# A change to a kernel

A Trainium2 kernel in raw Bass. Each change is traced through the code before it is run; then its result is given, and at the end why.

## The inputs

From the reference program:

~~~python
D_MODEL = 1024
BATCH = 1
SEQ = 1024
DEPTH = 1
HEAD_DIM = 64
N_HEADS_A = 8
N_HEADS_B = 8
N_HEADS = N_HEADS_A + N_HEADS_B
D_MIX = N_HEADS * HEAD_DIM
D_A = N_HEADS_A * HEAD_DIM
D_B = N_HEADS_B * HEAD_DIM
KV_RANK_A = 128
N_KV_A = 2
R_A = N_HEADS_A // N_KV_A
N_IDX_HEADS = 8
IDX_DIM = 64
TOPK_A = 256
N_KV_B = 2
R_B = N_HEADS_B // N_KV_B
D_KV_B = N_KV_B * HEAD_DIM
CMP_BLOCK = 32
CMP_STRIDE = 16
SLC_BLOCK = 64
N_SLC = 16
WINDOW = 512
N_BUCKETS = 32
MAX_DISTANCE = 1024
Q_BLOCK_A = 128
Q_BLOCK_B = 64
EPS = 1e-6
NEG_INF = -1e30
FORCE_BONUS = 1e4
ATTN_SCALE = HEAD_DIM ** -0.5
IDX_SCALE = IDX_DIM ** -0.5
IDX_W_SCALE = N_IDX_HEADS ** -0.5
PROJ_SIZES = (
    D_A, KV_RANK_A, N_IDX_HEADS * IDX_DIM, IDX_DIM, N_IDX_HEADS, D_A,
    D_B, D_KV_B, D_KV_B, D_KV_B, D_KV_B, D_KV_B, D_KV_B, N_HEADS_B * 3, D_B,
)
D_IN = sum(PROJ_SIZES)
PROJ_SPLITS = tuple(int(v) for v in np.cumsum(PROJ_SIZES)[:-1])
kernel_name = 'hybrid_dsa_nsa_parallel_heads'
def setup_inputs(seed: int = 0) -> dict:
    key = jax.random.key(seed)
    ks = jax.random.split(key, 24)
    f32 = jnp.float32
    def nrm(k, shape, scale):
        return jax.random.normal(k, shape, f32) * scale
    def gain(k, shape):
        return 1.0 + 0.01 * jax.random.normal(k, shape, f32)
    return {
        'x': nrm(ks[0], (BATCH, SEQ, D_MODEL), 1.0),
        'rel_bias': nrm(ks[1], (N_BUCKETS, N_HEADS), 0.5),
        'norm_g': gain(ks[2], (DEPTH, D_MODEL)),
        'w_in': nrm(ks[3], (DEPTH, D_MODEL, D_IN), D_MODEL ** -0.5),
        'b_gate_b': nrm(ks[4], (DEPTH, N_HEADS_B * 3), 0.1),
        'kv_norm_a': gain(ks[5], (DEPTH, KV_RANK_A)),
        'w_kv_up_a': nrm(ks[6], (DEPTH, KV_RANK_A, 2 * N_KV_A * HEAD_DIM), KV_RANK_A ** -0.5),
        'q_norm_a': gain(ks[7], (DEPTH, HEAD_DIM)),
        'k_norm_a': gain(ks[8], (DEPTH, HEAD_DIM)),
        'q_norm_b': gain(ks[9], (DEPTH, HEAD_DIM)),
        'k_norm_cmp': gain(ks[10], (DEPTH, HEAD_DIM)),
        'k_norm_slc': gain(ks[11], (DEPTH, HEAD_DIM)),
        'k_norm_win': gain(ks[12], (DEPTH, HEAD_DIM)),
        'cmp_pos_k': nrm(ks[13], (DEPTH, CMP_BLOCK, HEAD_DIM), 0.2),
        'cmp_pos_v': nrm(ks[14], (DEPTH, CMP_BLOCK, HEAD_DIM), 0.2),
        'w_cmp_k1': nrm(ks[15], (DEPTH, CMP_BLOCK * HEAD_DIM, HEAD_DIM), (CMP_BLOCK * HEAD_DIM) ** -0.5),
        'w_cmp_k2': nrm(ks[16], (DEPTH, HEAD_DIM, HEAD_DIM), HEAD_DIM ** -0.5),
        'w_cmp_v1': nrm(ks[17], (DEPTH, CMP_BLOCK * HEAD_DIM, HEAD_DIM), (CMP_BLOCK * HEAD_DIM) ** -0.5),
        'w_cmp_v2': nrm(ks[18], (DEPTH, HEAD_DIM, HEAD_DIM), HEAD_DIM ** -0.5),
        'w_out': nrm(ks[19], (DEPTH, D_MIX, D_MODEL), D_MIX ** -0.5),
    }
def setup_inputs(seed=0):
    import zlib
    import numpy as np
    out = dict(_drawn_inputs(seed))
    spreads = {}
    factors = {'norm_g': 8.0,
     'b_gate_b': 8.0,
     'kv_norm_a': 8.0,
     'q_norm_a': 8.0,
     'k_norm_a': 8.0,
     'q_norm_b': 8.0,
     'k_norm_cmp': 28.185,
     'k_norm_slc': 8.0,
     'k_norm_win': 8.0,
     'cmp_pos_k': 8.0,
     'cmp_pos_v': 6.607}
    for name, (base, spread) in spreads.items():
        noise = np.random.default_rng([zlib.crc32(name.encode()), seed]).standard_normal(out[name].shape)
        drawn = base * np.exp(spread * noise) if base else spread * noise
        out[name] = __import__('jax').numpy.asarray(drawn.astype(out[name].dtype))
    for name, factor in factors.items():
        out[name] = (out[name] * factor).astype(out[name].dtype)
    return out
~~~

## The kernel

This version passes the check below. Parts that the changes do not touch are left out, as marked.

~~~python
import math
from contextlib import ExitStack
import numpy as np
import concourse.bass as bass
from concourse import mybir
F32 = mybir.dt.float32
F32R = mybir.dt.float32r
BF16 = mybir.dt.bfloat16
I32 = mybir.dt.int32
ALU = mybir.AluOpType
ACT = mybir.ActivationFunctionType
AX = mybir.AxisListType
P = 128
D = 1024
L = 1024
NT = L // P
KT = D // P
HD = 64
NH = 8
NG = 2
TOPK = 256
T_SEL = TOPK // P
SEL_TILES = range(T_SEL, NT)
N_SEL = NT - T_SEL
WIN = 512
WB = WIN // P
CMP_BLOCK, CMP_STRIDE = 32, 16
N_C = (L - CMP_BLOCK) // CMP_STRIDE + 1
N_BUCKETS, MAX_DISTANCE = 32, 1024
EPS = 1e-6
NEG = -1e30
BANK = 512
CW = 256
C_QA, C_CKV, C_QI, C_KI, C_WI, C_ZA = 0, 512, 640, 1152, 1216, 1224
C_QB, C_KC, C_KS, C_GB, C_ZB, C_END = 1736, 2248, 2504, 3016, 3040, 3552
LINE = L + P - 1
REP = 32
CM = 2 * 63
CLINE = CMP_STRIDE * CM
CY = N_C + (NT - 1) * (P // CMP_STRIDE)
SEL_W = [P * (i + 1) for i in SEL_TILES]
SEL_OFF = [sum(SEL_W[:n]) for n in range(N_SEL + 1)]
SEL_TOT = SEL_OFF[-1]
N_BITS = 31
def t5_bucket(dist):
    n = np.maximum(dist, 0)
    exact = N_BUCKETS // 2
    nf = np.maximum(n, 1).astype(np.float32)
    log_b = exact + (np.log(nf / np.float32(exact)) / np.float32(math.log(MAX_DISTANCE / exact))
                     * np.float32(N_BUCKETS - exact)).astype(np.int32)
    return np.where(n < exact, n, np.minimum(log_b, N_BUCKETS - 1))
def one_hot(dist):
    out = np.zeros((N_BUCKETS + 1, dist.size), np.float32)
    row = np.where(dist < 0, N_BUCKETS, t5_bucket(dist))
    out[row, np.arange(dist.size)] = 1.0
    return out
def shape_constants():
# ... lines 58 to 61 left out
    return {
# ... lines 63 to 65 left out
        "c_bits": np.tile((2.0 ** np.arange(N_BITS - 1, -1, -1, dtype=np.float32))[None], (P, 1)),
        "c_bitsi": np.tile((1 << np.arange(N_BITS - 1, -1, -1)).astype(np.int32)[None], (P, 1)),
# ... lines 68 to 70 left out
def hybrid_layer(nc, x, rel_bias, norm_g, w_in, b_gate_b, kv_norm_a, w_kv_up_a, q_norm_a, k_norm_a, q_norm_b,
# ... lines 72 to 74 left out
    with ctx:
        def sb(name, shape, dt=F32):
            return ctx.enter_context(nc.sbuf_tensor(name, shape, dt))
        def sem(name):
            return ctx.enter_context(nc.semaphore(name))
        line_dram = nc.dram_tensor("line_dram", (2 * NH, REP, LINE), F32, kind="Internal").ap()
        z_dram = nc.dram_tensor("z_dram", (NT, P, D), F32, kind="Internal").ap()
        cline_dram = nc.dram_tensor("cline_dram", (NH, CLINE), F32, kind="Internal").ap()
        def overlay(n, *names):
            views = []
            for name in names[:-1]:
                with nc.sbuf_tensor(name, [P, n], F32) as view:
                    views.append(view)
            return views + [sb(names[-1], [P, n])]
        o_ht, = overlay(8192, "ht_hi")
        hT_hi = o_ht[:, :].rearrange("p (k t) -> p k t", k=KT)
        q_st = o_ht[:, 0:2048].rearrange("p (b part h t) -> p b part h t", b=2, part=2, h=NH // NG)
        o_raw, o_parts, o_strip = overlay(8192, "w_raw", "w_parts", "strip")
        wraw, wbuf = (o[:, :].rearrange("p (b part k c) -> p b part k c", b=2, part=2, k=KT) for o in (o_raw, o_parts))
        strip = o_strip[:, :].rearrange("p (h x) -> p h x", h=NH)
        o_x, o_lo, o_z = overlay(8192, "x_in", "ht_lo", "z")
        x_in, z = (o[:, :].rearrange("p (t c) -> p t c", t=NT) for o in (o_x, o_z))
        hT_lo = o_lo[:, :].rearrange("p (t k c) -> p t k c", t=NT, k=KT)
        o_keys, r_qk = overlay(14336, "keys", "r_qk")
        qa = r_qk[:, 0:4096].rearrange("p (t c) -> p t c", t=NT)
        qb = r_qk[:, 6144:10240].rearrange("p (t c) -> p t c", t=NT)
        kaT, ksT, kwT = (o_keys[:, at:at + 2048].rearrange("p (g t) -> p g t", g=NG) for at in (4096, 10240, 12288))
        wout = r_qk[:, 6144:14336].rearrange("p (k c) -> p k c", k=KT)
        ckv = r_qk[:, 0:1024].rearrange("p (t c) -> p t c", t=NT)
        ckvT = r_qk[:, 1024:2048]
        kcT_raw = r_qk[:, 3072:7168].rearrange("p (v g t) -> p v g t", v=2, g=NG)
        kiT = r_qk[:, 4096:5120]
        qiT = r_qk[:, 6144:10240].rearrange("p (m t) -> p m t", m=NH // 2)
        relu = r_qk[:, 10240:12288].rearrange("p (b c) -> p b c", b=2)
        square = [r_qk[:, 6144 + 1024 * n:7168 + 1024 * n] for n in range(2)]
        va = sb("va", [P, NT, NG * HD])
        vs = sb("vs", [P, NT, NG * HD])
        vw = sb("vw", [P, NT, NG * HD])
        x_res = [v[:, :, :].rearrange("p t c -> p (t c)") for v in (vs, vw)]
        selmask = sb("selmask", [P, SEL_TOT], BF16)
        r_y = sb("r_y", [P, 2 * (LINE + CLINE) + 66])
        oh = r_y[0:N_BUCKETS + 1, 0:LINE + CLINE]
        lines = r_y[0:2 * NH, LINE + CLINE:2 * (LINE + CLINE)]
        score = r_y[:, 0:SEL_TOT]
        tie = r_y[:, SEL_TOT:SEL_TOT + 512].bitcast(BF16)
        unsel = r_y[:, SEL_TOT + 512:SEL_TOT + 1024].bitcast(BF16)
        ties_to = r_y[:, SEL_TOT + 1024:SEL_TOT + 2048]
        mark = [tie, unsel]
        soft = r_y[:, 0:4096].rearrange("p (b c) -> p b c", b=4)
        probT = r_y[:, 4096:5632].rearrange("p (b c) -> p b c", b=3)
        q_dup = r_y[:, 5888:6400].rearrange("p (h two d) -> p h two d", h=NH // NG, two=2)
        yT = r_y[:, 0:2048].rearrange("p (b k t) -> p b k t", b=2, k=KT)
        r_nat = sb("r_nat", [P, 3 * BANK])
        nat = r_nat[:, 0:3 * CW].rearrange("p (b c) -> p b c", b=3)
        z_out = r_nat[:, 2 * BANK:3 * BANK].rearrange("p (b c) -> p b c", b=2)
        strip_c = r_nat[:, 0:NH * CY].rearrange("p (h y) -> p h y", h=NH)
        low = r_nat[:, 2 * BANK:3 * BANK].rearrange("p (b g t) -> p b g t", b=2, g=NG)
        o_acc = r_nat[:, 960:960 + CW]
        head_o = [r_y[:, 5632:5632 + CW], r_nat[:, 1280:1280 + CW]]
        eye = sb("eye", [P, P])
        eyeb = r_nat[:, 1216:1280].bitcast(BF16)
# ... lines 136 to 144 left out
        G_QA, G_KA, G_QB, G_KC, G_KS, G_KW, G_CKV = range(7)
# ... lines 146 to 175 left out
        ps = ctx.enter_context(nc.psum_tensor("ps", [P, 8, BANK], F32))
# ... lines 177 to 220 left out
        B_PIECES = [(L - P, L), (L - 4 * P, L - P), (0, L - 4 * P)]
# ... lines 222 to 224 left out
        s_qk = sem("s_qk")
        s_lg = sem("s_lg")
        s_ex = sem("s_ex")
        s_t = sem("s_t")
        s_pta = sem("s_pta")
        s_ptd = sem("s_ptd")
        s_pv = sem("s_pv")
        s_oe = sem("s_oe")
        s_fin = sem("s_fin")
        s_wo = sem("s_wo")
        s_xr = [sem(f"s_xr{b}") for b in range(2)]
        s_yt = sem("s_yt")
        s_yta = sem("s_yta")
        s_ytd = sem("s_ytd")
        s_op = sem("s_op")
        s_oadd = sem("s_oadd")
        s_out = [sem(f"s_out{b}") for b in range(2)]
        (CH_QI0, CH_QI1, CH_SMALL, CH_KS, CH_KW, CH_KC, CH_W1, CH_QB0, CH_QB1, CH_QA0, CH_QA1, CH_Z0, CH_Z1, CH_Z2,
         CH_Z3) = range(15)
        N_CHUNKS = 15
        w_src = w_in[0].rearrange("(k p) c -> p k c", p=P)
        JJ = CMP_BLOCK // 2
        w1_src = [w.rearrange("a (jj r) c -> r (a jj) c", r=P) for w in (w_cmp_k1, w_cmp_v1)]
        w1 = wraw[:, CH_W1 % 2, 0, :, :].rearrange("p k c -> p (k c)").rearrange("p (v j c) -> p v j c", v=2, j=JJ)
        KI_AT, SMALL_AT, SMALL_W = 0, HD, P + NH + 3 * NH
# ... lines 250 to 259 left out
        SPLIT_LEAD = 0
        def chunk_arrived(c):
            return 16 * sum(chunk_count[n] for n in range(c % 2, c + 1, 2))
# ... lines 263 to 266 left out
        N_EARLY = len(units)
# ... lines 268 to 278 left out
        CHUNK_OF = {"kiT": CH_SMALL, "small": CH_SMALL, "ks": CH_KS, "kw": CH_KW, "kcT": CH_KC, "qb0": CH_QB0,
                    "qb1": CH_QB1, "qa0": CH_QA0, "qa1": CH_QA1, "z0": CH_Z0, "z1": CH_Z1, "z2": CH_Z2, "z3": CH_Z3}
        def chunk_of(u):
            if u[0] == "qiT":
                return (CH_QI0, CH_QI1)[u[1] // 2]
            return CHUNK_OF.get(u[0])
# ... lines 285 to 291 left out
        KEY_TRS = len(trs) - 2
        sjobs = [(i, h) for i in SEL_TILES for h in range(NH)]
        LAG = 3
# ... lines 295 to 327 left out
        for what, n in stage_order:
# ... lines 329 to 333 left out
        HG = NH // NG
        jobs = []
# ... lines 336 to 341 left out
        def set_of(job):
            return (job[0], job[1], job[2] // HG)
# ... lines 344 to 349 left out
        FIRST_A = jobs.index(("a", 0, 0))
        def first_block(job):
            return max(0, job[1] - WB) if job[0] == "w" else 0
# ... lines 353 to 358 left out
        chunks = [blocks[n:n + 4] for n in range(0, len(blocks), 4)]
# ... lines 360 to 364 left out
        def pt_wait(eng, k):
            if chunk_dve[k]:
                eng.wait_ge(s_ptd, sum(chunk_dve[:k + 1]))
            else:
                eng.wait_ge(s_pta, k + 1 - sum(chunk_dve[:k + 1]))
        PV_LAG = 2
        events = [("q", 0)]
        issued = 0
        for k, c in enumerate(chunks):
            while issued < len(jobs) and issued <= c[-1][0] + 2:
                if issued in first_job and stage_of[issued] + 1 < len(stages):
                    events.append(("q", stage_of[issued] + 1))
                events.append(("qk", issued))
                issued += 1
            events.append(("t", k))
            if k >= PV_LAG:
                events.append(("pv", k - PV_LAG))
        events += [("pv", k) for k in range(len(chunks) - PV_LAG, len(chunks))]
        turns = [e for e in events if e[0] in ("t", "q")]
        turn_of = {e: n for n, e in enumerate(turns)}
        def turn_wait(eng, e):
            if turn_of[e] >= 2:
                what, n = turns[turn_of[e] - 2]
                if what == "t":
                    pt_wait(eng, n)
                else:
                    eng.wait_ge(s_qlo, n + 1)
        def ends_set(n, pos):
            return pos + 1 == len(blocks) or set_of(jobs[blocks[pos + 1][0]]) != set_of(jobs[n])
# ... lines 394 to 400 left out
        N_LINE = len(line_parts)
# ... lines 402 to 409 left out
        for half in range(2):
# ... lines 411 to 416 left out
        N_FIRST, N_CONST = len(first_loads), len(const_loads)
        def key_dst(m):
            kind, t = trs[m]
            if kind == "kc":
                return kcT[:, :, :]
            return {"ks": ksT, "kw": kwT, "up": kaT}[kind][:, :, t * P:(t + 1) * P]
        def queries(kind, t):
            at = int(kind[2]) * CW
            return (qb if kind[1] == "b" else qa)[:, t, at:at + CW]
        block = ctx.enter_context(nc.Block())
        @block.sync
        def _(sp):
# ... lines 429 to 432 left out
            def load_chunk(c):
                if c - 2 == CH_W1:
                    sp.wait_ge(s_cmp, 1)
                elif c >= 2:
                    sp.wait_ge(s_pr, last_unit[c - 2] + 1)
                if c == CH_W1:
                    for v in range(2):
                        sp.dma_start(w1[:, v, :, :], w1_src[v]).then_inc(s_w[c % 2], 16)
                else:
                    for at, col, n in chunk_loads[c]:
                        sp.dma_start(wraw[:, c % 2, 0, :, at:at + n], w_src[:, :, col:col + n]).then_inc(s_w[c % 2], 16)
            def store_z(q):
                for t in range(NT):
                    sp.wait_ge(s_pre, unit_no[(f"z{q}", t, 0)] + 1)
                    sp.dma_start(z_dram[t, :, q * CW:(q + 1) * CW], z_out[:, t % 2, :])\
                      .then_inc(s_zout[t % 2], 16)
            for c in range(N_CHUNKS):
# ... lines 450 to 456 left out
                if c == 1:
                    sp.wait_ge(s_linesb, N_LINE)
                    sp.dma_start(line_dram, lines[:, 0:LINE].unsqueeze(1).to_broadcast([2 * NH, REP, LINE]))\
                      .then_inc(s_lined, 16)
                    sp.dma_start(cline_dram, lines[0:NH, LINE:LINE + CLINE]).then_inc(s_lined, 16)
                if c == CH_SMALL:
                    sp.wait_ge(s_pre, unit_no[("kiT", 0, 1)] + 1)
# ... lines 464 to 466 left out
            sp.wait_ge(s_lined, 32)
            sp.wait_ge(s_tre, len(trs))
            for pb in range(P // CMP_STRIDE):
                src = bass.AP(tensor=cline_dram.tensor, offset=7 - pb, ap=[[CM, CMP_STRIDE], [CLINE, NH], [1, CY]])
                sp.dma_start(strip_c[pb * CMP_STRIDE:(pb + 1) * CMP_STRIDE, :, :], src).then_inc(s_cstrip, 16)
            sp.wait_ge(s_pr, len(units))
            for b in range(2):
                sp.wait_ge(s_zout[b], 16 * 4 * NT // 2)
            def load_strip(line, heads, c0, c1, sem):
                h0, h1 = heads
                for b in range(P // REP):
                    src = bass.AP(tensor=line_dram.tensor, offset=line * REP * LINE + P - 1 - REP * b + c0,
                                  ap=[[LINE - 1, REP], [REP * LINE, h1 - h0], [1, c1 - c0]])
                    sp.dma_start(strip[b * REP:(b + 1) * REP, h0:h1, c0:c1], src).then_inc(sem, 16)
            for n, (c0, c1) in enumerate(B_PIECES):
                load_strip(NH, (0, NH), c0, c1, s_bstrip[n])
                if n == 0:
                    for t in range(NT):
                        sp.dma_start(z[:, t, :], z_dram[t]).then_inc(s_zin[t], 16)
            for g in range(NG):
                sp.wait_ge(s_lg, first_job[stages.index((False, NT - 1, g)) + 1])
                load_strip(g * HG, (g * HG, (g + 1) * HG), 0, L, s_astrip[g])
            sp.wait_ge(s_qk, FIRST_A)
            sp.dma_start(wout[:, :, :], w_out[0].rearrange("(k p) c -> p k c", p=P)).then_inc(s_wo, 16)
            sp.wait_ge(s_oe, set_no[("a", 0, 0)])
            for t in range(2):
                sp.dma_start(x_res[t], x[0, t * P:(t + 1) * P, :]).then_inc(s_xr[t], 16)
            for t in range(NT):
                sp.wait_ge(s_oadd, t + 1)
                sp.dma_start(out[0, t * P:(t + 1) * P, :], x_res[t % 2]).then_inc(s_out[t % 2], 16)
                if t + 2 < NT:
                    sp.wait_ge(s_out[t % 2], 16 * (t // 2 + 1))
                    sp.dma_start(x_res[t % 2], x[0, (t + 2) * P:(t + 3) * P, :]).then_inc(s_xr[t % 2], 16)
            for b in range(2):
                sp.wait_ge(s_out[b], 16 * NT // 2)
        @block.gpsimd
        def _(pool):
            chain = [0]
            def link(ins):
                chain[0] += 1
                ins.then_inc(s_gp, 1)
                pool.wait_ge(s_gp, chain[0])
            nc.gpsimd.memset(rel[N_BUCKETS:N_BUCKETS + 1, :], NEG).then_inc(s_ncst, 1)
            pool.wait_ge(s_ncst, 1)
            link(nc.gpsimd.memset(minus_half[:, :], -0.5))
            nc.gpsimd.memset(vc[:, :, :, :], 0.0).then_inc(s_zero, 1)
            pool.wait_ge(s_zero, 1)
            nc.gpsimd.memset(kc64, 0.0).then_inc(s_zero, 1)
            pool.wait_ge(s_zero, 2)
            pool.wait_ge(s_const, 16 * N_CONST)
            for n, col in enumerate((G_QA, G_QB)):
                nc.gpsimd.tensor_scalar(gain[:, col:col + 1], gain[:, col:col + 1], HD ** -0.5, None,
                                        ALU.mult).then_inc(s_ncst, 1)
                pool.wait_ge(s_ncst, n + 2)
            for n in range(2):
                pool.wait_ge(s_sqx, 4 * (n + 1))
                part = ssx[:, 4 * n:4 * n + 4]
                link(nc.gpsimd.tensor_scalar(part, part, 1.0 / D, EPS, ALU.mult, ALU.add))
                nc.gpsimd.tensor_tensor(part, part, minus_half[:, 0:4], ALU.pow).then_inc(s_rx, 1)
            def norm(n):
                kind, t = norms[n]
                if kind == "kc":
                    pool.wait_ge(s_cme, 4)
                else:
                    pool.wait_ge(s_pre, unit_no[("small" if kind == "ckv" else kind, t, 0)] + 1)
                if kind == "ckv":
                    ss, cols, w = ssq[:, n % 3, 0:1], ckv[:, t, :], P
# ... lines 534 to 562 left out
            def mask_diagonals(seen_value):
                pool.wait_ge(s_flip, seen_value)
                for n, i in enumerate(SEL_TILES):
                    d = score[:, SEL_OFF[n] + i * P:SEL_OFF[n] + (i + 1) * P]
                    nc.gpsimd.affine_select(out=d, in_=d, compare_op=ALU.is_ge, fill=NEG, base=0,
                                            pattern=[[-1, P]], channel_multiplier=1).then_inc(s_mask, 1)
                pool.wait_ge(s_mask, N_SEL * seen_value)
            def split(c):
                pool.wait_ge(s_whi, split_no[c] + 1)
                w = chunk_width[c]
                raw, lo, hi = wraw[:, c % 2, 0, :, 0:w], wbuf[:, c % 2, 0, :, 0:w], wbuf[:, c % 2, 1, :, 0:w]
                nc.gpsimd.tensor_tensor(lo.bitcast(F32R), raw, hi, ALU.subtract).then_inc(s_wlo, 1)
                pool.wait_ge(s_wlo, split_no[c] + 1)
# ... lines 576 to 595 left out
            def dup(m):
                if m:
                    pool.wait_ge(s_qt, m)
                is_a, i, g = stages[m]
                q = (qa if is_a else qb)[:, i, g * CW:(g + 1) * CW].rearrange("p (h d) -> p h d", h=HG)
                nc.gpsimd.tensor_copy(q_dup[:, :, :, :], q.unsqueeze(2).to_broadcast([P, HG, 2, HD])).then_inc(s_dup, 1)
                pool.wait_ge(s_dup, m + 1)
            def add_up(s):
                br, i, g = sets[s]
                c0 = g * CW + (0 if br == "a" else BANK)
                zy = z[:, i, c0:c0 + CW]
                if br == "c":
                    return
                pool.wait_ge(s_oe, s + 1)
                if br == "s":
                    nc.gpsimd.tensor_tensor(o_acc, o_acc, head_o[s % 2], ALU.add).then_inc(s_fin, 1)
                elif br == "w":
                    link(nc.gpsimd.tensor_tensor(o_acc, o_acc, head_o[s % 2], ALU.add))
                    pool.wait_ge(s_zin[i], 16)
                    nc.gpsimd.tensor_tensor(zy, zy, o_acc, ALU.mult).then_inc(s_fin, 1)
                else:
                    nc.gpsimd.tensor_tensor(zy, zy, head_o[s % 2], ALU.mult).then_inc(s_fin, 1)
                pool.wait_ge(s_fin, added[s])
            def make_masks():
                for b in range(2):
                    pool.wait_ge(s_zout[b], 16 * 4 * NT // 2)
                nc.gpsimd.memset(eyeb[:, :], 0.0).then_inc(s_masks, 1)
                pool.wait_ge(s_masks, 1)
                nc.gpsimd.memset(winb[:, :], 0.0).then_inc(s_masks, 1)
                pool.wait_ge(s_masks, 2)
                nc.gpsimd.affine_select(out=eyeb[:, :], in_=eyeb[:, :], compare_op=ALU.not_equal, fill=1.0, base=0,
                                        pattern=[[-1, P]], channel_multiplier=1).then_inc(s_masks, 1)
                pool.wait_ge(s_masks, 3)
                nc.gpsimd.affine_select(out=winb[:, :], in_=winb[:, :], compare_op=ALU.is_gt, fill=NEG, base=0,
                                        pattern=[[1, P]], channel_multiplier=-1).then_inc(s_masks, 1)
                pool.wait_ge(s_masks, 4)
            pool.wait_ge(s_sel, 1)
            dup(0)
            for what, n in events:
                if what == "q" and n + 1 < len(stages):
                    dup(n + 1)
                    if n == 1:
                        make_masks()
                elif what == "pv":
                    for s in ended[n]:
                        add_up(s)
        @block.scalar
        def _(act):
            sqo = [0]
            def squares(src, ss, w):
                if sqo[0] >= 2:
                    act.wait_ge(s_sqo, sqo[0] - 1)
                nc.scalar.activation(junk[0:src.shape[0], sqo[0] % 2, 0:w], src, ACT.Square,
                                     accum_out=ss).then_inc(s_sqo, 1)
                sqo[0] += 1
            for t in range(NT):
                act.wait_ge(s_x[t], 16)
                if t >= 2:
                    act.wait_ge(s_sqx, t - 1)
                nc.scalar.activation(square[t % 2], x_in[:, t, :], ACT.Square,
                                     accum_out=ssx[:, t:t + 1]).then_inc(s_sqx, 1)
            act.wait_ge(s_const, 16 * N_CONST)
            act.wait_ge(s_ncst, 3)
            def split(c):
                act.wait_ge(s_w[c % 2], chunk_arrived(c))
                w = chunk_width[c]
                nc.scalar.activation(wbuf[:, c % 2, 1, :, 0:w].bitcast(F32R), wraw[:, c % 2, 0, :, 0:w],
                                     ACT.Copy).then_inc(s_whi, 1)
            split(0)
            for c in range(2 * KT):
                act.wait_ge(s_ht, c + 1)
                half, k = divmod(c, KT)
                nc.scalar.activation(hT_hi[:, k, half * BANK:(half + 1) * BANK].bitcast(F32R), ps[:, c % 8, :], ACT.Copy,
                                     scale=gx[:, k:k + 1]).then_inc(s_hact, 1)
            split(1)
            def free_nat(n):
                if n >= 3 and norms[n - 3][0] in ("ks", "kw", "up"):
                    act.wait_ge(s_tr, tr_no[norms[n - 3]] + 1)
                elif n >= 3:
                    act.wait_ge(s_nrm, n - 2)
            def unit(u):
                kind, a, half = units[u]
                act.wait_ge(s_pr, u + 1)
                bank = ps[:, u % 4, :]
                if kind == "qiT":
                    nc.scalar.activation(qiT[:, a, half * BANK:(half + 1) * BANK], bank, ACT.Copy).then_inc(s_pre, 1)
                elif kind == "kiT":
                    nc.scalar.activation(kiT[0:HD, half * BANK:(half + 1) * BANK], bank[0:HD, :],
                                         ACT.Copy).then_inc(s_pre, 1)
                elif kind == "small":
                    n = norm_no[("ckv", a)]
# ... lines 687 to 689 left out
                    nc.scalar.activation(widx[:, a, :], bank[:, P:P + NH], ACT.Copy, scale=NH ** -0.5)
                    nc.scalar.activation(gates[:, a, :], bank[:, P + NH:P + NH + 3 * NH], ACT.Copy).then_inc(s_pre, 1)
                elif kind in ("ks", "kw", "up"):
                    n = norm_no[(kind, a)]
# ... lines 694 to 737 left out
            def compress_steps():
                act.wait_ge(s_cmp, 1)
                nc.scalar.activation(hid_c[:, :], ps[0:HD, 6:8, 256], ACT.Copy).then_inc(s_cme, 1)
                act.wait_ge(s_cme, 1)
                for v in range(2):
                    nc.scalar.activation(hid[:, v * NG:(v + 1) * NG, 0:N_C],
                                         ps[0:HD, 6 + v, 0:2 * N_C].rearrange("p (g c) -> p g c", g=NG),
                                         ACT.Gelu_apprx_tanh, bias=hid_c[:, v:v + 1]).then_inc(s_cme, 1)
            def compress_results():
# ... lines 747 to 750 left out
                for g in range(NG):
                    squares(src[:, g * HD:(g + 1) * HD], ssq[0:N_C, n % 3, g:g + 1], HD)
                act.wait_ge(s_zero, 2)
                for two in range(2):
                    nc.scalar.activation(kc[:, :, two, :], src[:, 0:P].rearrange("p (g d) -> p g d", g=NG), ACT.Copy)
# ... lines 756 to 760 left out
            def score_relu(n):
                i, h = sjobs[n]
                act.wait_ge(s_sc, n + 1)
                if n >= 2:
                    act.wait_ge(s_acc, n - 1)
                w = P * (i + 1)
                nc.scalar.activation(relu[:, n % 2, 0:w],
                                     ps[:, 4 + 2 * (n % 2):6 + 2 * (n % 2), :].rearrange("p b c -> p (b c)")[:, 0:w],
                                     ACT.Relu, scale=HD ** -0.5).then_inc(s_relu, 1)
            for step in stage_order:
# ... lines 771 to 781 left out
                elif what == "split":
                    split(n)
            act.wait_ge(s_gate, 1)
            nc.scalar.activation(gates[:, :, :], gates[:, :, :], ACT.Sigmoid).then_inc(s_gate, 1)
            for what, n in events:
                if what == "qk":
                    br, i, h = jobs[n]
                    act.wait_ge(s_lg, n + 1)
                    s = set_no[set_of(jobs[n])]
                    if br == "c":
                        v = soft[:, n % 4, 0:CW].rearrange("p (h c) -> p h c", h=HG)[:, :, 0:N_C]
                        nc.scalar.activation(v, v, ACT.Exp).then_inc(s_ex, 1)
                    else:
                        w = P * (i + 1 - first_block(jobs[n]))
                        if s >= 4 and h % HG == 0:
                            act.wait_ge(s_oe, s - 3)
                        nc.scalar.activation(soft[:, n % 4, 0:w], soft[:, n % 4, 0:w], ACT.Exp, scale=-1.0,
                                             bias=nmax[:, n % 4, 0:1],
                                             accum_out=rsum[:, s % 4, h % HG:h % HG + 1]).then_inc(s_ex, 1)
                elif what == "q":
                    act.wait_ge(s_qt, n + 1)
                    if n >= 2:
                        act.wait_ge(s_qk, first_job[n - 1])
                    g = G_QA if stages[n][0] else G_QB
                    nc.scalar.activation(q_st[:, n % 2, 0, :, :].rearrange("p h t -> p (h t)").bitcast(F32R),
                                         ps[:, 4 + turn_of[what, n] % 2, :], ACT.Copy,
                                         scale=gain[:, g:g + 1]).then_inc(s_qhi, 1)
                elif what == "t" and not chunk_dve[n]:
                    act.wait_ge(s_t, n + 1)
                    if n >= 3:
                        act.wait_ge(s_pv, n - 2)
                    nc.scalar.activation(probT[:, n % 3, :], ps[:, 4 + turn_of[what, n] % 2, :], ACT.Copy).then_inc(s_pta, 1)
            for t in range(NT):
                act.wait_ge(s_yt, 2 * t + 1)
                if t >= 2:
                    act.wait_ge(s_op, t - 1)
                nc.scalar.activation(yT[:, t % 2, 0:4, :], ps[:, 4 + 2 * (t % 2), :].rearrange("p (k t) -> p k t", k=4),
                                     ACT.Copy).then_inc(s_yta, 1)
        @block.vector
        def _(dve):
            chain = [0]
            def link(ins):
                chain[0] += 1
                ins.then_inc(s_dv, 1)
                dve.wait_ge(s_dv, chain[0])
            for n, (m, at, cn) in enumerate(line_parts):
                dve.wait_ge(s_line, n + 1)
                nc.vector.tensor_copy(lines[0:m, at:at + cn], ps[0:m, n, 0:cn]).then_inc(s_linesb, 1)
            for t in range(NT):
                dve.wait_ge(s_rx, t // 4 + 1)
                nc.vector.tensor_scalar(x_in[:, t, :], x_in[:, t, :], ssx[:, t:t + 1], None, ALU.mult).then_inc(s_h, 1)
            for c in range(2 * KT):
                dve.wait_ge(s_hact, c + 1)
                half, k = divmod(c, KT)
                nc.vector.scalar_tensor_tensor(
                    out=hT_lo[:, 4 * half:4 * half + 4, k, :].bitcast(F32R),
                    in0=ps[:, c % 8, :].rearrange("p (t c) -> p t c", t=4), scalar=gx[:, k:k + 1],
                    in1=hT_hi[:, k, half * BANK:(half + 1) * BANK].rearrange("p (t c) -> p t c", t=4),
                    op0=ALU.mult, op1=ALU.subtract).then_inc(s_hdve, 1)
            dve.wait_ge(s_pre, N_EARLY)
            nc.vector.tensor_tensor(gates[:, :, :], gates[:, :, :],
                                    bgate[:, :].unsqueeze(1).to_broadcast([P, NT, 3 * NH]), ALU.add).then_inc(s_gate, 1)
            dve.wait_ge(s_lined, 32)
            for n, (i, h) in enumerate(sjobs):
# ... lines 846 to 851 left out
                else:
                    dve.wait_ge(s_acc, n)
                    nc.vector.scalar_tensor_tensor(out=y, in0=relu[:, n % 2, 0:w], scalar=widx[:, i, h:h + 1], in1=y,
                                                   op0=ALU.mult, op1=ALU.add).then_inc(s_acc, 1)
            dve.wait_ge(s_acc, len(sjobs))
            nc.vector.memset(cur[:, :], 0).then_inc(s_flip, 1)
            dve.wait_ge(s_mask, N_SEL)
            def count(op, at, out, start=None):
                for n in range(N_SEL):
                    w = SEL_W[n]
                    if n >= 2:
                        dve.wait_ge(s_dv, chain[0] - 1)
                    chain[0] += 1
                    nc.vector.tensor_scalar(mark[n % 2][:, 0:w], score[:, SEL_OFF[n]:SEL_OFF[n] + w],
                                            0.0 if at is None else at[:, n:n + 1],
                                            None if start is None else start[:, n:n + 1],
                                            op, ALU.add, accum_out=out[:, n:n + 1]).then_inc(s_dv, 1)
                dve.wait_ge(s_dv, chain[0])
# ... lines 870 to 932 left out
            def finish(s, k):
                br, i, g = sets[s]
                r = rinv[:, s % 2, :]
                if br == "a":
                    link(nc.vector.reciprocal(r, rsum[:, s % 4, :]))
                else:
                    gate = gates[:, i, :].rearrange("p (h b) -> p h b", b=3)[:, g * HG:(g + 1) * HG, "csw".index(br)]
                    link(nc.vector.reciprocal(r, rsum[:, s % 4, :]))
                    link(nc.vector.tensor_tensor(r, r, gate, ALU.mult))
                if br == "c":
                    dst, o_ps = o_acc, ps[:, 6 + s % 2, 0:CW].rearrange("p (h d) -> p h d", h=HG)
                    if s:
                        dve.wait_ge(s_fin, added[s - 1])
                else:
                    dst = head_o[s % 2]
                    o_ps = ps[:, 6 + s % 2, :].rearrange("p (h g d) -> p h g d", h=HG, g=NG)[:, :, g, :]
                    if s >= 2 and added[s - 2]:
                        dve.wait_ge(s_fin, added[s - 2])
                dve.wait_ge(s_pv, k + 1)
                nc.vector.tensor_tensor(dst.rearrange("p (h d) -> p h d", h=HG), o_ps,
                                        r.unsqueeze(2).to_broadcast([P, HG, HD]), ALU.mult).then_inc(s_oe, 1)
            for what, n in events:
                if what == "qk":
                    br, i, h = jobs[n]
                    if n >= 3 and jobs[n - 3][0] == "c":
# ... lines 958 to 960 left out
                        link(nc.vector.tensor_reduce(rsum[:, set_no[set_of(jobs[m])] % 4, 0:HG], lg, AX.X, ALU.add))
                    dve.wait_ge(s_qk, n + 1)
                    if n >= 4:
                        dve.wait_ge(s_t, last_chunk[n - 4] + 1)
# ... lines 965 to 992 left out
                        nc.vector.tensor_copy(probT[:, k % 3, :], ps[:, 4 + turn_of[what, k] % 2, :]).then_inc(s_ptd, 1)
                elif what == "q":
                    dve.wait_ge(s_qhi, n + 1)
                    g = G_QA if stages[n][0] else G_QB
                    nc.vector.scalar_tensor_tensor(
                        out=q_st[:, n % 2, 1, :, :].rearrange("p h t -> p (h t)").bitcast(F32R),
                        in0=ps[:, 4 + turn_of[what, n] % 2, :], scalar=gain[:, g:g + 1],
                        in1=q_st[:, n % 2, 0, :, :].rearrange("p h t -> p (h t)"), op0=ALU.mult,
                        op1=ALU.subtract).then_inc(s_qlo, 1)
                else:
                    for s in ended[n]:
                        finish(s, n)
            def add_x(t):
                dve.wait_ge(s_op, t + 1)
                dve.wait_ge(s_xr[t % 2], 16 * (t // 2 + 1))
                nc.vector.tensor_tensor(x_res[t % 2], ps[:, 2 * (t % 2):2 * (t % 2) + 2, :].rearrange("p b c -> p (b c)"),
                                        x_res[t % 2], ALU.add).then_inc(s_oadd, 1)
            for t in range(NT):
                dve.wait_ge(s_yt, 2 * t + 2)
                if t >= 2:
                    dve.wait_ge(s_op, t - 1)
                nc.vector.tensor_copy(yT[:, t % 2, 4:8, :],
                                      ps[:, 5 + 2 * (t % 2), :].rearrange("p (k t) -> p k t", k=4)).then_inc(s_ytd, 1)
                if t:
                    add_x(t - 1)
            add_x(NT - 1)
        @block.tensor
        def _(pe):
            mm = nc.tensor.matmul
            pe.wait_ge(s_first, 16 * N_FIRST)
            pe.wait_ge(s_ncst, 1)
            for n, (m, at, cn) in enumerate(line_parts):
                lhs = rel[:, :] if m == 2 * NH else rel[:, NH:2 * NH]
                mm(ps[0:m, n, 0:cn], lhs, oh[:, at:at + cn], start=True, stop=True).then_inc(s_line, 1)
            pe.wait_ge(s_linesb, N_LINE)
            for c in range(2 * KT):
                half, k = divmod(c, KT)
                if k == 0:
                    pe.wait_ge(s_h, 4 * (half + 1))
                if c >= 8:
                    pe.wait_ge(s_hdve, c - 7)
# ... lines 1034 to 1036 left out
                last.then_inc(s_ht, 1)
            pe.wait_ge(s_hdve, 2 * KT)
            def unit(u):
                kind, a, half = units[u]
                if u >= 4:
                    pe.wait_ge(s_pre, u - 3)
                if kind == "up":
                    if a == 0:
                        pe.wait_ge(s_tre, 2)
                    mm(ps[:, u % 4, 0:2 * P], ckvT[:, a * P:(a + 1) * P], wup[:, :], start=True, stop=True).then_inc(s_pr, 1)
                    return
                ch = chunk_of(units[u])
# ... lines 1049 to 1120 left out
            def compress_out():
                pe.wait_ge(s_cme, 3)
                for v in range(2):
                    for g in range(NG):
                        for at in (0, HD)[0:1 + v]:
                            last = mm(ps[at:at + N_C, 6, (v * NG + g) * HD:(v * NG + g + 1) * HD],
                                      hid[:, v * NG + g, 0:N_C], w2[:, v, :], start=True, stop=True)
                last.then_inc(s_cmp, 1)
# ... lines 1129 to 1143 left out
            for what, n in events:
                if what == "qk":
# ... lines 1146 to 1156 left out
                    if br == "c":
                        for q in range(HG):
                            for part in range(2):
                                last = mm(ps[:, b0, q * HD:(q + 1) * HD], q_st[:, m % 2, part, q, :].bitcast(F32R),
                                          kcT[:, h // HG, :].bitcast(F32R), start=(part == 0), stop=(part == 1))
                        last.then_inc(s_qk, 1)
                        continue
                    kT = {"a": kaT, "s": ksT, "w": kwT}[br]
                    k0 = first_block(jobs[n]) * P
                    w = (i + 1) * P - k0
                    for b in range(0, w, BANK):
# ... lines 1168 to 1177 left out
                        elif br == "w" and i >= WB and b == 0:
                            last = mm(dst[:, 0:P], eyeb[:, :], winb[:, :], start=False, stop=True)
                    last.then_inc(s_qk, 1)
                elif what == "t":
                    pe.wait_ge(s_ex, chunks[n][-1][0] + 1)
                    turn_wait(pe, (what, n))
                    for q, (jn, h, j) in enumerate(chunks[n]):
                        dst = ps[:, 4 + turn_of[what, n] % 2, q * P:(q + 1) * P]
                        c0 = h * P if jobs[jn][0] == "c" else (j - first_block(jobs[jn])) * P
                        last = nc.tensor.transpose(dst, soft[:, jn % 4, c0:c0 + P], eye[:, :])
                    last.then_inc(s_t, 1)
                elif what == "q":
                    pe.wait_ge(s_dup, n + 1)
                    turn_wait(pe, (what, n))
                    for q in range(HG):
                        last = nc.tensor.transpose(ps[:, 4 + turn_of[what, n] % 2, q * P:(q + 1) * P],
                                                   q_dup[:, q, :, :].rearrange("p two d -> p (two d)"), eye[:, :])
                    last.then_inc(s_qt, 1)
                else:
                    pt_wait(pe, n)
                    for q, (jn, h, j) in enumerate(chunks[n]):
                        br, i, _ = jobs[jn]
                        s = set_no[set_of(jobs[jn])]
                        first = j == first_block(jobs[jn])
                        if first and h % HG == 0 and s >= 2:
                            pe.wait_ge(s_oe, s - 1)
                        cols = slice(q * P, (q + 1) * P)
                        if br == "c":
# ... lines 1206 to 1211 left out
                    last.then_inc(s_pv, 1)
            def y_transpose(t):
                for half in range(2):
                    for k in range(4):
                        c0 = (4 * half + k) * P
                        last = nc.tensor.transpose(ps[:, 4 + 2 * (t % 2) + half, k * P:(k + 1) * P], z[:, t, c0:c0 + P],
                                                   eye[:, :])
                    last.then_inc(s_yt, 1)
            pe.wait_ge(s_fin, added[-1])
            pe.wait_ge(s_wo, 16)
            y_transpose(0)
            for t in range(NT):
                if t + 1 < NT:
                    y_transpose(t + 1)
                pe.wait_ge(s_yta, t + 1)
                pe.wait_ge(s_ytd, t + 1)
                if t >= 2:
                    pe.wait_ge(s_oadd, t - 1)
                for half in range(2):
                    for k in range(KT):
                        last = mm(ps[:, 2 * (t % 2) + half, :], yT[:, t % 2, k, :], wout[:, k, half * BANK:(half + 1) * BANK],
                                  start=(k == 0), stop=(k == KT - 1))
                last.then_inc(s_op, 1)
_INS = ["x", "rel_bias", "norm_g", "w_in", "b_gate_b", "kv_norm_a", "w_kv_up_a", "q_norm_a", "k_norm_a", "q_norm_b",
        "k_norm_cmp", "k_norm_slc", "k_norm_win", "cmp_pos_k", "cmp_pos_v", "w_cmp_k1", "w_cmp_k2", "w_cmp_v1",
        "w_cmp_v2", "w_out"]
def kernel(**inputs):
    import concourse.bacc as bacc
    from concourse.bass_utils import run_bass_kernel_spmd
    nc = bacc.Bacc("TRN2", target_bir_lowering=False, num_devices=1)
    arrays = {name: np.ascontiguousarray(inputs[name]) for name in _INS} | shape_constants()
    aps = {name: nc.dram_tensor(f"in_{name}", a.shape, mybir.dt.from_np(a.dtype), kind="ExternalInput").ap()
           for name, a in arrays.items()}
    out = nc.dram_tensor("out", (1, L, D), F32, kind="ExternalOutput").ap()
    hybrid_layer(nc, out=out, **aps)
    r = run_bass_kernel_spmd(nc, [{f"in_{name}": a for name, a in arrays.items()}], core_ids=[0])
    return r.results[0]["out"]
~~~

## The check

Each version is built for the chip and then run in the instruction-level simulator with its race detector on. The run must end, and the outputs must be finite and agree with the reference within bounds. A version can fail by a data race, a semaphore race, a deadlock, NaN or inf, wrong values, a read of memory that it has not written, or a refusal by the build. The simulator fills memory that was never written with NaN and refuses most reads of bytes that still belong to an earlier tile. The race detector takes semaphore waits and drains, with what follows from them, as order. Queue order serves between TensorE's matmuls and transposes, except in the row-tile case below; on another engine it does not order a compute instruction's write after an earlier compute instruction's read, whatever the distance. It also counts as data races, when nothing orders them, two engines on one PSUM bank and 32-partition quadrant, reads included; two matmuls from different row tiles of one tiling mode into one bank and quadrant; and two Pool instructions in which different Q7 cores both read or both write the same 16 partitions, the cores being counted from each operand's start partition. A wait on an engine's compute instruction covers its earlier compute instructions. Most reads of SBUF or PSUM bytes last written under another tensor's name are refused, padding included.

## Change 1, to the kernel above

~~~diff
--- before.py
+++ after.py
@@ -86,7 +86,7 @@
                 with nc.sbuf_tensor(name, [P, n], F32) as view:
                     views.append(view)
             return views + [sb(names[-1], [P, n])]
-        o_ht, = overlay(8192, "ht_hi")
+        o_ht, o_wo1 = overlay(8192, "ht_hi", "wout_1")
         hT_hi = o_ht[:, :].rearrange("p (k t) -> p k t", k=KT)
         q_st = o_ht[:, 0:2048].rearrange("p (b part h t) -> p b part h t", b=2, part=2, h=NH // NG)
         o_raw, o_parts, o_strip = overlay(8192, "w_raw", "w_parts", "strip")
@@ -99,7 +99,11 @@
         qa = r_qk[:, 0:4096].rearrange("p (t c) -> p t c", t=NT)
         qb = r_qk[:, 6144:10240].rearrange("p (t c) -> p t c", t=NT)
         kaT, ksT, kwT = (o_keys[:, at:at + 2048].rearrange("p (g t) -> p g t", g=NG) for at in (4096, 10240, 12288))
-        wout = r_qk[:, 6144:14336].rearrange("p (k c) -> p k c", k=KT)
+        wout_raw = [o[:, at:at + 4096].rearrange("p (k c) -> p k c", k=KT) for o, at in ((r_qk, 6144), (o_wo1, 2048))]
+        wout_lo = [o[:, at:at + 4096].rearrange("p (k c) -> p k c", k=KT) for o, at in ((o_keys, 6144), (o_ht, 2048))]
+        wout_hi = [[o[:, at + 1024 * n:at + 1024 * (n + 1)].rearrange("p (k c) -> p k c", k=2) for n in range(2)]
+                   for o, at in ((o_keys, 10240), (o_keys, 12288), (o_ht, 6144), (o_ht, 0))]
+        wout_hi = [wout_hi[0] + wout_hi[1], wout_hi[2] + wout_hi[3]]
         ckv = r_qk[:, 0:1024].rearrange("p (t c) -> p t c", t=NT)
         ckvT = r_qk[:, 1024:2048]
         kcT_raw = r_qk[:, 3072:7168].rearrange("p (v g t) -> p v g t", v=2, g=NG)
@@ -112,7 +116,8 @@
         vw = sb("vw", [P, NT, NG * HD])
         x_res = [v[:, :, :].rearrange("p t c -> p (t c)") for v in (vs, vw)]
         selmask = sb("selmask", [P, SEL_TOT], BF16)
-        r_y = sb("r_y", [P, 2 * (LINE + CLINE) + 66])
+        o_yt, r_y = overlay(2 * (LINE + CLINE) + 66, "y_parts", "r_y")
+        yT = o_yt[:, 0:4096].rearrange("p (b part k t) -> p b part k t", b=2, part=2, k=KT)
         oh = r_y[0:N_BUCKETS + 1, 0:LINE + CLINE]
         lines = r_y[0:2 * NH, LINE + CLINE:2 * (LINE + CLINE)]
         score = r_y[:, 0:SEL_TOT]
@@ -123,7 +128,6 @@
         soft = r_y[:, 0:4096].rearrange("p (b c) -> p b c", b=4)
         probT = r_y[:, 4096:5632].rearrange("p (b c) -> p b c", b=3)
         q_dup = r_y[:, 5888:6400].rearrange("p (h two d) -> p h two d", h=NH // NG, two=2)
-        yT = r_y[:, 0:2048].rearrange("p (b k t) -> p b k t", b=2, k=KT)
         r_nat = sb("r_nat", [P, 3 * BANK])
         nat = r_nat[:, 0:3 * CW].rearrange("p (b c) -> p b c", b=3)
         z_out = r_nat[:, 2 * BANK:3 * BANK].rearrange("p (b c) -> p b c", b=2)
@@ -231,7 +235,9 @@
         s_pv = sem("s_pv")
         s_oe = sem("s_oe")
         s_fin = sem("s_fin")
-        s_wo = sem("s_wo")
+        s_wo = [sem(f"s_wo{n}") for n in range(2)]
+        s_ohi = sem("s_ohi")
+        s_olo = sem("s_olo")
         s_xr = [sem(f"s_xr{b}") for b in range(2)]
         s_yt = sem("s_yt")
         s_yta = sem("s_yta")
@@ -380,6 +386,10 @@
             if k >= PV_LAG:
                 events.append(("pv", k - PV_LAG))
         events += [("pv", k) for k in range(len(chunks) - PV_LAG, len(chunks))]
+        N_PIECES = KT
+        for p in range(N_PIECES):
+            at = ("qk", FIRST_A + 24 + 4 * p) if p < N_PIECES - 2 else ("t", len(chunks) - 1)
+            events.insert(events.index(at) + 1 + max(0, p - (N_PIECES - 2)), ("wout", p))
         turns = [e for e in events if e[0] in ("t", "q")]
         turn_of = {e: n for n, e in enumerate(turns)}
         def turn_wait(eng, e):
@@ -487,7 +497,9 @@
                 sp.wait_ge(s_lg, first_job[stages.index((False, NT - 1, g)) + 1])
                 load_strip(g * HG, (g * HG, (g + 1) * HG), 0, L, s_astrip[g])
             sp.wait_ge(s_qk, FIRST_A)
-            sp.dma_start(wout[:, :, :], w_out[0].rearrange("(k p) c -> p k c", p=P)).then_inc(s_wo, 16)
+            for n in range(2):
+                sp.dma_start(wout_raw[n], w_out[0, :, n * BANK:(n + 1) * BANK].rearrange("(k p) c -> p k c", p=P))\
+                  .then_inc(s_wo[n], 16)
             sp.wait_ge(s_oe, set_no[("a", 0, 0)])
             for t in range(2):
                 sp.dma_start(x_res[t], x[0, t * P:(t + 1) * P, :]).then_inc(s_xr[t], 16)
@@ -639,6 +651,13 @@
                 elif what == "pv":
                     for s in ended[n]:
                         add_up(s)
+                elif what == "wout":
+                    half, pair = divmod(n, KT // 2)
+                    pool.wait_ge(s_ohi, n + 1)
+                    k = slice(2 * pair, 2 * pair + 2)
+                    nc.gpsimd.tensor_tensor(wout_lo[half][:, k, :].bitcast(F32R), wout_raw[half][:, k, :],
+                                            wout_hi[half][pair], ALU.subtract).then_inc(s_olo, 1)
+                    pool.wait_ge(s_olo, n + 1)
         @block.scalar
         def _(act):
             sqo = [0]
@@ -798,6 +817,13 @@
                         nc.scalar.activation(soft[:, n % 4, 0:w], soft[:, n % 4, 0:w], ACT.Exp, scale=-1.0,
                                              bias=nmax[:, n % 4, 0:1],
                                              accum_out=rsum[:, s % 4, h % HG:h % HG + 1]).then_inc(s_ex, 1)
+                elif what == "wout":
+                    half, pair = divmod(n, KT // 2)
+                    act.wait_ge(s_wo[half], 16)
+                    if n == N_PIECES - 2:
+                        act.wait_ge(s_qk, len(jobs))
+                    nc.scalar.activation(wout_hi[half][pair].bitcast(F32R), wout_raw[half][:, 2 * pair:2 * pair + 2, :],
+                                         ACT.Copy).then_inc(s_ohi, 1)
                 elif what == "q":
                     act.wait_ge(s_qt, n + 1)
                     if n >= 2:
@@ -812,11 +838,13 @@
                         act.wait_ge(s_pv, n - 2)
                     nc.scalar.activation(probT[:, n % 3, :], ps[:, 4 + turn_of[what, n] % 2, :], ACT.Copy).then_inc(s_pta, 1)
             for t in range(NT):
-                act.wait_ge(s_yt, 2 * t + 1)
-                if t >= 2:
-                    act.wait_ge(s_op, t - 1)
-                nc.scalar.activation(yT[:, t % 2, 0:4, :], ps[:, 4 + 2 * (t % 2), :].rearrange("p (k t) -> p k t", k=4),
-                                     ACT.Copy).then_inc(s_yta, 1)
+                for half in range(2):
+                    act.wait_ge(s_yt, 2 * t + half + 1)
+                    if t >= 2:
+                        act.wait_ge(s_op, t - 1)
+                    nc.scalar.activation(yT[:, t % 2, 0, 4 * half:4 * half + 4, :].bitcast(F32R),
+                                         ps[:, 4 + 2 * (t % 2) + half, :].rearrange("p (k t) -> p k t", k=4),
+                                         ACT.Copy).then_inc(s_yta, 1)
         @block.vector
         def _(dve):
             chain = [0]
@@ -999,7 +1027,7 @@
                         in0=ps[:, 4 + turn_of[what, n] % 2, :], scalar=gain[:, g:g + 1],
                         in1=q_st[:, n % 2, 0, :, :].rearrange("p h t -> p (h t)"), op0=ALU.mult,
                         op1=ALU.subtract).then_inc(s_qlo, 1)
-                else:
+                elif what == "pv":
                     for s in ended[n]:
                         finish(s, n)
             def add_x(t):
@@ -1008,11 +1036,12 @@
                 nc.vector.tensor_tensor(x_res[t % 2], ps[:, 2 * (t % 2):2 * (t % 2) + 2, :].rearrange("p b c -> p (b c)"),
                                         x_res[t % 2], ALU.add).then_inc(s_oadd, 1)
             for t in range(NT):
-                dve.wait_ge(s_yt, 2 * t + 2)
-                if t >= 2:
-                    dve.wait_ge(s_op, t - 1)
-                nc.vector.tensor_copy(yT[:, t % 2, 4:8, :],
-                                      ps[:, 5 + 2 * (t % 2), :].rearrange("p (k t) -> p k t", k=4)).then_inc(s_ytd, 1)
+                for half in range(2):
+                    dve.wait_ge(s_yta, 2 * t + half + 1)
+                    k = slice(4 * half, 4 * half + 4)
+                    nc.vector.tensor_tensor(yT[:, t % 2, 1, k, :].bitcast(F32R),
+                                            ps[:, 4 + 2 * (t % 2) + half, :].rearrange("p (k t) -> p k t", k=4),
+                                            yT[:, t % 2, 0, k, :], ALU.subtract).then_inc(s_ytd, 1)
                 if t:
                     add_x(t - 1)
             add_x(NT - 1)
@@ -1193,7 +1222,7 @@
                         last = nc.tensor.transpose(ps[:, 4 + turn_of[what, n] % 2, q * P:(q + 1) * P],
                                                    q_dup[:, q, :, :].rearrange("p two d -> p (two d)"), eye[:, :])
                     last.then_inc(s_qt, 1)
-                else:
+                elif what == "pv":
                     pt_wait(pe, n)
                     for q, (jn, h, j) in enumerate(chunks[n]):
                         br, i, _ = jobs[jn]
@@ -1218,19 +1247,21 @@
                                                    eye[:, :])
                     last.then_inc(s_yt, 1)
             pe.wait_ge(s_fin, added[-1])
-            pe.wait_ge(s_wo, 16)
             y_transpose(0)
             for t in range(NT):
                 if t + 1 < NT:
                     y_transpose(t + 1)
-                pe.wait_ge(s_yta, t + 1)
-                pe.wait_ge(s_ytd, t + 1)
+                pe.wait_ge(s_ytd, 2 * t + 2)
                 if t >= 2:
                     pe.wait_ge(s_oadd, t - 1)
                 for half in range(2):
-                    for k in range(KT):
-                        last = mm(ps[:, 2 * (t % 2) + half, :], yT[:, t % 2, k, :], wout[:, k, half * BANK:(half + 1) * BANK],
-                                  start=(k == 0), stop=(k == KT - 1))
+                    if t == 0:
+                        pe.wait_ge(s_olo, N_PIECES // 2 * (half + 1))
+                    for n, (wp, yp) in enumerate(((1, 0), (1, 1), (0, 0))):
+                        for k in range(KT):
+                            w = wout_hi[half][k // 2][:, k % 2, :] if wp else wout_lo[half][:, k, :]
+                            last = mm(ps[:, 2 * (t % 2) + half, :], yT[:, t % 2, yp, k, :].bitcast(F32R), w.bitcast(F32R),
+                                      start=(n == 0 and k == 0), stop=(n == 2 and k == KT - 1))
                 last.then_inc(s_op, 1)
 _INS = ["x", "rel_bias", "norm_g", "w_in", "b_gate_b", "kv_norm_a", "w_kv_up_a", "q_norm_a", "k_norm_a", "q_norm_b",
         "k_norm_cmp", "k_norm_slc", "k_norm_win", "cmp_pos_k", "cmp_pos_v", "w_cmp_k1", "w_cmp_k2", "w_cmp_v1",
~~~

### Trace

1. The diff, hunk by hunk.
- `o_ht, o_wo1 = overlay(8192, "ht_hi", "wout_1")`: two names over one 8192-column range.
- `wout` becomes `wout_raw`, `wout_lo`, `wout_hi` in `r_qk`, `keys`, `ht_hi`, `wout_1`.
- `r_y` gains the overlay name `y_parts`; `yT` becomes `[P, 2, 2, 8, 128]` in columns 0:4096.
- `s_wo` becomes two semaphores; `s_ohi`, `s_olo` are new.
- Eight `("wout", p)` events are inserted.
- SP makes two weight DMAs; ACT writes hi pieces, Pool writes lo pieces.
- ACT makes both yT hi halves, DVE both lo halves, from banks 4 to 7.
- DVE and PE `else` become `elif what == "pv"`.
- PE runs three F32R products into banks 0 to 3, waiting on `s_ytd` and `s_olo`.

2. Layout of the overlays. `overlay` frees all names but the last, so the last keeps the space and SBUF does not grow. `CLINE` = 16*126 = 2016 and `LINE` = 1151, so `r_y` has 2*3167+66 = 6400 columns; `yT` takes 4096.
Weight columns:
- raw[0]: `r_qk` 6144:10240. lo[0]: `keys` at the same columns.
- raw[1]: `wout_1` 2048:6144. lo[1]: `ht_hi` at the same columns.
- hi[0]: `keys` 10240:12288 (pieces 0, 1) and 12288:14336 (2, 3).
- hi[1]: `ht_hi` 6144:8192 (pieces 4, 5) and 0:2048 (6, 7).
Each piece is 2*512 = 1024 columns, and `wout_hi[0] + wout_hi[1]` makes a list of four, indexed by pair 0..3. Shapes agree at `[128, 2, 512]`.

3. Does the lo write in place spoil a later read under the raw name? Pool piece p reads raw columns of pair p and writes exactly those bytes under the other name. ACT has read that pair already, since Pool has `pool.wait_ge(s_ohi, n + 1)`. Piece p+1 reads other bytes, still last written by the DMA under the raw name. PE reads lo only under `keys` or `ht_hi`, the names Pool wrote. Input and output patterns are identical, element by element, so no unread element is overwritten.

4. Are the destinations free when the DMAs start? SP has passed `sp.wait_ge(s_pr, len(units))`, which ends the projection reads of `hT_hi`, and then `sp.wait_ge(s_qk, FIRST_A)`. The old `wout` covered `r_qk` 6144:14336 behind that same wait, which means qb, ksT and kwT had been consumed: qb goes through dup, transpose and qk. kaT lies at 4096:6144, below lo[0], and qa at 0:4096. raw[1] starts at 2048, above `q_st`. The hidden view definitions could place something else in `o_ht`; the printed lines show only `hT_hi` and `q_st`.
ACT's hi pieces 0 to 5 follow `act.wait_ge(s_wo[half], 16)`, so they inherit SP's order.

5. Pieces 6 and 7 land on `q_st`, at 0:2048. Can a qk matmul still read it? At n = 6 = `N_PIECES - 2`, ACT executes `act.wait_ge(s_qk, len(jobs))`. Every job increments `s_qk` once, the "c" branch included, so all reads of `q_st` are over. DVE's read of part 0 fed the queries of those jobs. Piece 7 follows on ACT behind the same wait.

6. p = 0..5 go after `("qk", FIRST_A + 24 + 4p)`, offsets 24 to 44; the "a" jobs number 8 tiles * 8 heads = 64 if the hidden list is full, and `events.index` would raise if offset 44 were missing. p = 6 goes to index("t", last)+1, p = 7 to +2, hence order 6, 7. `turns` filters on "t" and "q", so bank parity is unchanged. DVE and PE now ignore "wout" through `elif what == "pv"`; without that, `finish` would run on a wrong index.

7. Could the new waits close a cycle? At p = 0 Pool waits for ACT at the same place in the list. ACT's earlier events need DVE `s_lg`, PE `s_qt`, `s_qk`, `s_t` and `s_pv`, and `s_oe` of earlier sets; these need Pool only for events already passed, and `dup(n + 1)` runs one stage ahead. ACT's `s_wo` needs SP, which needs `s_qk` at FIRST_A, 25 jobs earlier. At p = 6 all qk events stand before the last "t", so PE reaches them without ACT's piece 6. Pool then does its last `add_up` calls, and PE's `s_fin` wait is met. None of the new waits points forward in the list.

8. yT over `soft`. The new `yT` covers all four soft buffers rather than two. ACT's first write follows `act.wait_ge(s_yt, 1)`; PE's y transposes are issued after `pe.wait_ge(s_fin, added[-1])` and after every soft transpose, and the wait covers PE's earlier instructions. DVE's last soft work precedes its final `s_oe`, which Pool awaited before `s_fin`. probT (4096:5632) and `head_o[0]` (5632:) stay outside.

9. Final loop by hand.
- t = 0: transposes give `s_yt` 1 (bank 4), 2 (bank 5). ACT reads bank 4 at 1 and gives `s_yta` 1; DVE then reads bank 4 while ACT may read bank 5. The Trainium skill's PSUM page counts read against read in one bank and quadrant as a collision, so this handoff matters: `dve.wait_ge(s_yta, 2 * t + half + 1)` separates them per bank. PE may be in banks 6, 7 with `y_transpose(1)`, different again.
- t = 1: before its matmuls PE issues `y_transpose(2)` into 4, 5. It passed `s_ytd >= 2` at t = 0, and each DVE read follows ACT's read of that half.
- t = 2: ACT rewrites buffer 0 after `s_op >= 1`. DVE's `s_yta >= 5` carries ACT's wait, and PE's reads of both parts by t = 0 are over.
- t = 7: ACT waits `s_yt` 15, 16 and `s_op >= 6`; DVE reaches `s_ytd` 16, and PE waits 16. Counts close exactly.

10. Matmuls. At t = 0, half 0 needs `s_olo` 4 and half 1 needs 8; Pool's increments carry ACT's hi writes through `s_ohi`. Removing `pe.wait_ge(s_wo, 16)` loses nothing for the same reason. The product list is hi*hi, whi*ylo, wlo*yhi, in one group: start only at n = 0, k = 0, stop at n = 2, k = 7. Banks 0..3 keep `s_oadd >= t - 1`. The dropped term is lo*lo, small. Does an F32R operand lack its rounding? hi weights, lo weights, yT hi and yT lo are all written with `.bitcast(F32R)`.

11. Operand rules. Pool touches SBUF only. DVE's subtraction has one PSUM input and one SBUF input, within the PSUM page's limit of one PSUM tensor input. ACT writes SBUF. Each DMA fills `[128, 8, 512]` with its own semaphore reaching 16. Pool's neighbours end in waits (`s_dup`, `s_fin`, `s_olo`), and all use 128 partitions.

12. Hidden lines (unit, norm, tr_out, shape_constants, compress, compress_results, score_dots, some view definitions) hold nothing that the printed changes decide. No fault was found. The riskiest new access is ACT's write of hi pieces 6 and 7 over `q_st`, closed by `act.wait_ge(s_qk, len(jobs))`; next is the shared bank read, closed by DVE's `s_yta` wait. The forecast is a pass.

Verdict before the run: it passes the check (chance of passing: 88 in 100).

### Result

The version passed the check.

## Why change 1 passed

A near version failed with a data race:

~~~text
PsumBankConflict: PSUM bank conflict (core 0): PE WRITE(ps) and the earlier DVE READ(ps) both use PSUM bank 6, partitions 0-31, and nothing orders them: the earlier instruction is DVE instruction #1030 and engine PE is only synchronized with DVE instructions through #1028.
Prior Instruction I-4972 : DVE TensorTensor wait:S[s_pv]>=155 out=[dt.float32@r_y_set+5632:[[6400, 128], [1, 256]]] in=[dt.float32@ps_set+3072:[[4096, 128], [128, 4], [1, 64]], dt.float32@rinv_set:[[8, 128], [1, 4], [0, 64]]] op=AluOpType.mult  update:S[s_oe]++1
[cut]
~~~

From that version to this one:

~~~diff
--- before.py
+++ after.py
@@ -1028,5 +1028,5 @@
                         in1=q_st[:, n % 2, 0, :, :].rearrange("p h t -> p (h t)"), op0=ALU.mult,
                         op1=ALU.subtract).then_inc(s_qlo, 1)
-                else:
+                elif what == "pv":
                     for s in ended[n]:
                         finish(s, n)
@@ -1223,5 +1223,5 @@
                                                    q_dup[:, q, :, :].rearrange("p two d -> p (two d)"), eye[:, :])
                     last.then_inc(s_qt, 1)
-                else:
+                elif what == "pv":
                     pt_wait(pe, n)
                     for q, (jn, h, j) in enumerate(chunks[n]):
~~~

The easiest place to break is the dispatch over `events`. Eight `("wout", p)` entries now stand in the list that every compute engine walks, but only ACT and Pool have work for them. On DVE and PE the last branch was a bare `else:`, which would take them as PV work. `elif what == "pv":` on both engines keeps them out.

The near version has `else:` in both places. There PE, at "wout" n = 0..7, repeats the PV matmuls of chunks 0..7 into banks 6 and 7, behind `pt_wait` and `s_oe` counts met long before, and each repeat increments `s_pv` once too often, which weakens DVE's later `dve.wait_ge(s_pv, k + 1)`. DVE repeats `finish(s, n)` for any set ended in those chunks, and each repeat increments `s_oe` once too often, which weakens PE's later `pe.wait_ge(s_oe, s - 1)`.

The message shows DVE reading bank 6 behind `s_pv>=155`. That is a genuine `finish` with k = 154, since a repeat would wait for at most 8. PE's write is ordered only through DVE #1028, not #1030. Likely it is a repeated matmul. PE's instruction is not shown.

The deciding rule is the check's, and the PSUM page agrees: two engines on one bank and quadrant need an order.

On a chip. No chip run of this version is shown, and a pass in the simulator leaves that open.

The trace in hindsight. The forecast was right. Step 6 decided it: "DVE and PE now ignore "wout" through `elif what == "pv"`". It followed the consequence only for DVE, as `finish` on a wrong index, and left out PE's repeated matmuls in banks 6 and 7 and their surplus `s_pv`. Step 6's 64 "a" jobs and step 4's view of `o_ht` rest on left-out lines. The pass settles, for the simulator, the cycle doubt of step 7, the overwrite of `q_st` in step 5, the names in step 3, and the bank handoff from ACT to DVE in step 9.

To carry over. When a new kind of event enters a list that several engines walk, check every engine's closing `else:`: it may run the old work again with the new index, behind waits already met and with surplus semaphore increments.
